# A change to a kernel

A Trainium2 kernel in raw Bass. Each change is traced through the code before it is run; then its result is given, and at the end why.

## The inputs

From the reference program:

~~~python
D_MODEL = 2048
BATCH = 1
SEQ = 256
DEPTH = 2
N_MIXERS = 2
HEAD_DIM = 64
N_HEADS = D_MODEL // HEAD_DIM
SWA_KV_HEADS = 8
SWA_GROUP = N_HEADS // SWA_KV_HEADS
WINDOW = 128
BLOCK = 128
ROPE_THETA = 500000.0
ROT_DIM = HEAD_DIM // 4
D_FF = int(math.ceil((8 * D_MODEL / 3) / 256) * 256)
N_SWA = (DEPTH + 1) // 2
N_FOX = DEPTH // 2
RMS_EPS = 1e-6
kernel_name = "hybrid_swa_sink_fox_swiglu_sandwich"
_drawn_inputs = setup_inputs
def setup_inputs(seed: int = 0) -> dict:
    key = jax.random.key(seed)
    ks = jax.random.split(key, 10)
    f32 = jnp.float32
    x = jax.random.normal(ks[0], (BATCH, SEQ, D_MODEL), f32)
    positions = jnp.broadcast_to(jnp.arange(SEQ, dtype=jnp.int32), (BATCH, SEQ)).astype(jnp.int32)
    norm_gains = 1.0 + 0.05 * jax.random.normal(ks[1], (DEPTH, 4, D_MODEL), f32)
    swa_in_dim = (N_HEADS + 2 * SWA_KV_HEADS) * HEAD_DIM
    swa_w_in = jax.random.normal(ks[2], (N_SWA, D_MODEL, swa_in_dim), f32) * D_MODEL ** -0.5
    swa_sinks = 0.5 * jax.random.normal(ks[3], (N_SWA, N_HEADS), f32)
    swa_w_out = jax.random.normal(ks[4], (N_SWA, N_HEADS * HEAD_DIM, D_MODEL), f32) * (N_HEADS * HEAD_DIM) ** -0.5
    fox_in_dim = 3 * N_HEADS * HEAD_DIM + N_HEADS
    fox_w_in = jax.random.normal(ks[5], (N_FOX, D_MODEL, fox_in_dim), f32) * D_MODEL ** -0.5
    fox_b_f = 2.0 + 0.5 * jax.random.normal(ks[6], (N_FOX, N_HEADS), f32)
    fox_w_out = jax.random.normal(ks[7], (N_FOX, N_HEADS * HEAD_DIM, D_MODEL), f32) * (N_HEADS * HEAD_DIM) ** -0.5
    ffn_w_gate_up = jax.random.normal(ks[8], (DEPTH, D_MODEL, 2 * D_FF), f32) * D_MODEL ** -0.5
    ffn_w_down = jax.random.normal(ks[9], (DEPTH, D_FF, D_MODEL), f32) * D_FF ** -0.5
    return {"x": x, "positions": positions, "norm_gains": norm_gains,
            "swa_w_in": swa_w_in, "swa_sinks": swa_sinks, "swa_w_out": swa_w_out,
            "fox_w_in": fox_w_in, "fox_b_f": fox_b_f, "fox_w_out": fox_w_out,
            "ffn_w_gate_up": ffn_w_gate_up, "ffn_w_down": ffn_w_down}
def setup_inputs(seed=0):
    import zlib
    import numpy as np
    out = dict(_drawn_inputs(seed))
    spreads = {}
    factors = {}
    for name, (base, spread) in spreads.items():
        noise = np.random.default_rng([zlib.crc32(name.encode()), seed]).standard_normal(out[name].shape)
        drawn = base * np.exp(spread * noise) if base else spread * noise
        out[name] = __import__('jax').numpy.asarray(drawn.astype(out[name].dtype))
    for name, factor in factors.items():
        out[name] = (out[name] * factor).astype(out[name].dtype)
    return out
~~~

## The kernel

This version passes the check below. Parts that the changes do not touch are left out, as marked.

~~~python
from contextlib import ExitStack
import concourse.bass as bass
import numpy as np
from concourse import mybir
from concourse.alu_op_type import AluOpType as ALU
F32 = mybir.dt.float32
F32R = mybir.dt.float32r
I32 = mybir.dt.int32
ACT = mybir.ActivationFunctionType
AX = mybir.AxisListType
P = 128
D = 2048
SEQ = 256
NT = SEQ // P
KT = D // P
CH = 512
NC_D = D // CH
DH = 64
NH = D // DH
GH = CH // DH
NG = NH // GH
KV = 8
D_FF = 5632
FG = D_FF // CH
ROT = DH // 4
HALF = ROT // 2
EPS = 1e-6
SCALE = DH ** -0.5
THETA = 500000.0
NEG = -1.0e30
LOWEST = -3.0e38
ON_PE = 1
UT = 16
STEPS = NT * UT
RING = 24
STAGE = 8
PAIR = 2
NSTAGE = STAGE // PAIR
LOOP_UNITS = 3
LT = LOOP_UNITS * UT
SWA_UNITS = 2 + NG
FOX_UNITS = 3 * NG
U_SWA = 0
U_SWA_OUT = U_SWA + SWA_UNITS
U_FFN = [U_SWA_OUT + NC_D, 0]
U_FOX = U_FFN[0] + 3 * FG
U_FOX_OUT = U_FOX + FOX_UNITS
U_FFN[1] = U_FOX_OUT + NC_D
U_END = U_FFN[1] + 3 * FG
STD = dict(scores={6: (0, 1), 22: (2, 3)},
           maxima={6: (0, 1), 8: (2, 3), 22: (4, 5), 24: (6, 7)},
           exps={7: 0, 8: 1, 10: 2, 11: 3, 23: 4, 24: 5, 26: 6, 27: 7},
           scaled={9: 0, 13: 1, 25: 2, 29: 3}, turned={},
           pv={36: (0, 1), 54: (2, 3)}, out={37: 0, 55: 1})
LAST = dict(scores={6: (0, 1), 24: (2,), 31: (3,)},
            maxima={6: (0, 1), 8: (2, 3), 24: (4, 5), 31: (6, 7)},
            exps={7: 0, 8: 1, 10: 2, 11: 3, 25: 4, 26: 5, 32: 6, 33: 7},
            scaled={10: 0, 14: 1, 28: 2, 35: 3},
            turned={15: 0, 17: 1, 19: 2, 21: 3, 31: 4, 33: 5, 38: 6, 40: 7},
            pv={26: (0, 1), 43: (2, 3)}, out={})
FOX = dict(scores={14: (0, 1), 34: (2, 3)},
           maxima={14: (0, 1), 20: (2, 3), 34: (4, 5), 40: (6, 7)},
           exps={15: 0, 16: 1, 21: 2, 22: 3, 35: 4, 36: 5, 41: 6, 42: 7},
           scaled={19: 0, 25: 1, 39: 2, 45: 3}, turned={},
           pv={49: (0,), 60: (1,), 69: (2,), 80: (3,)}, out={61: 0, 81: 1})
FOX_LAST = dict(scores={14: (0, 1), 34: (2, 3)},
                maxima={14: (0, 1), 16: (2, 3), 34: (4, 5), 36: (6, 7)},
                exps={15: 0, 16: 1, 18: 2, 19: 3, 35: 4, 36: 5, 38: 6, 39: 7},
                scaled={17: 0, 21: 1, 37: 2, 41: 3},
                turned={22: 0, 24: 1, 26: 2, 28: 3, 46: 4, 48: 5, 50: 6, 52: 7},
                pv={43: (0, 1), 60: (2, 3)}, out={})
QK_ATTENDED = 22
HP = GH // 2
X0_STEPS = {1: (22, 24, 26, 28), 2: (25, 27, 29, 31), 3: (22, 24, 26, 28)}
X0_REST_STEPS = {1: (24, 26, 28, 30), 2: (27, 29, 31, 32), 3: (24, 26, 28, 30)}
Y_GAIN_STEPS = {2: (23, 28, 30), 4: (23, 27)}
X_STEPS = {1: (8, 11, 14, 18), 2: (9, 12, 14, 18), 3: (8, 11, 14, 18)}
X_REST_STEPS = {1: (10, 13, 16, 20), 2: (10, 13, 15, 19), 3: (10, 13, 16, 20)}
FG_STEPS = dict(split=34, gate=42, copy=44, turn=46, z=48, exp=50, log=52, cumulate=56, read=57)
HIDDEN_TURNED = {(1, 17): (0, 0), (1, 19): (0, 1), (2, 1): (1, 0), (2, 3): (1, 1)}
HIDDEN_HI = {(1, 25): 0, (2, 5): 1}
HIDDEN_LO = {(1, 23): 0, (2, 5): 1}
HIDDEN_LO_LAST = {(1, 23): 0, (2, 9): 1}
Q = 32
KEYS_TURNED = (1, 4, 7, 10)
QUERIES_TURNED = (18, 20)
P_STORED = {12: 0, 16: 1, 28: 2, 32: 3}
P_LOADED = {24: 0, 28: 1, 40: 2, 44: 3}
EARLY_O = {20 + 2 * kp: kp for kp in range(4)}
LATE_O = {0: [(0, 1)], 2: [(1, 1)], 4: [(2, 1)], 5: [(3, 1)], 10: [(4, 0), (4, 1)], 25: [(5, 0), (5, 1)],
          28: [(6, 0), (6, 1)], 44: [(7, 0), (7, 1)]}
LATE_O_FOX = {0: [(0, 1)], 2: [(1, 1)], 4: [(2, 1)], 5: [(3, 1)], 8: [(4, 0), (4, 1)], 10: [(5, 0), (5, 1)],
              14: [(6, 0), (6, 1)], 34: [(7, 0), (7, 1)]}
OUT_PHASES = ((0, 0, 0, 8), (0, 1, 0, 8), (1, 0, 0, 8), (1, 1, 0, 8), (0, 0, 8, 12), (0, 1, 8, 12), (1, 0, 8, 12), (1, 1, 8, 12),
              (0, 0, 12, 16), (0, 1, 12, 16), (1, 0, 12, 16), (1, 1, 12, 16))
OUT_STEPS = [(c, t, j) for c, t, first, end in OUT_PHASES for j in range(first, end)]
OUT_TILES = [(c, j) for c, t, j in OUT_STEPS if t == 0]
def step_order(s, first=False):
    if first:
        return s // 4 % 2, s // 8 * 4 + s % 4
    return s // UT, s % UT
def transposes_in_order():
    number = {}
    def use(*key):
        number[key] = len(number)
    for u in range(SWA_UNITS + 1):
        if u in (1, 3, 4, 5, 6):
            use("qk", {1: 0}.get(u, u - 1), 1)
        if u in (0, 2, 3, 4, 5):
            use("qk", u, 0)
    for c in range(NG):
        use("qk", U_FOX + 3 * c + 1, 1)
    return number
TR = transposes_in_order()
TR_LOOP = TR[("qk", U_FOX + 7, 1)] - TR[("qk", U_FOX + 4, 1)]
def build(nc, x, positions, norm_gains, swa_w_in, swa_sinks, swa_w_out,
          fox_w_in, fox_b_f, fox_w_out, ffn_w_gate_up, ffn_w_down, out):
    with ExitStack() as ctx:
        def sb(name, shape, dt=F32):
            return ctx.enter_context(nc.sbuf_tensor(name, shape, dt))
        def sem(name):
            return ctx.enter_context(nc.semaphore(name))
        ring_hi = sb("ring_hi", [P, RING, CH], F32R)
        ring_lo = sb("ring_lo", [P, RING, CH], F32R)
        stage = sb("stage", [P, STAGE, CH])
        x_sb = sb("x_sb", [P, NT, D])
        a_hi = sb("a_hi", [P, KT, SEQ], F32R)
        a_lo = sb("a_lo", [P, KT, SEQ], F32R)
        ident = sb("ident", [P, P])
        mask = sb("mask", [P, 3, P])
        g_t = sb("g_t", [P, 2 * 4 * KT])
        rope_c = sb("rope_c", [P, NT, ROT])
        rope_s = sb("rope_s", [P, NT, ROT])
        sinks = sb("sinks", [P, NH])
        sinks_p = sb("sinks_p", [P, NH])
        b_f = sb("b_f", [P, NH])
        ones = sb("ones", [P, 1])
        inv_freq = sb("inv_freq", [P, HALF])
        half_pow = sb("half_pow", [P, 1])
        pos_i = sb("pos_i", [P, NT], I32)
        pos_f = sb("pos_f", [P, NT])
        ssq = sb("ssq", [P, NT, NC_D])
        xsq = sb("xsq", [P, NT])
        post_ms = sb("post_ms", [P, NT])
        post_r = sb("post_r", [P, NT])
        pre_ms = sb("pre_ms", [P, NT])
        pre_r = sb("pre_r", [P, NT])
        carrier = sb("carrier", [P, 1])
        row_mx = sb("row_mx", [P, GH, NT])
        neg_mx = sb("neg_mx", [P, GH, NT])
        den = sb("den", [P, GH, NT])
        rden = sb("rden", [P, GH, NT])
        KB = 1024
        arena = sb("arena", [P, 51 * 1024 // 4])
        base = arena.manual_sbuf_range[0] if arena.manual_sbuf_range else nc.lookup_mloc(arena).addr
        base = (base + 127) // 4096 * 4096 + 3968 if base % 4096 > 3968 else base // 4096 * 4096 + 3968
        def at(name, offset, shape, dt=F32):
            return nc.alloc_sbuf_tensor_at(name, shape, dt, offset=base + offset)
        o_t = at("o_t", 0, [P, KT, SEQ])
        stg = at("stg", 16 * KB, [P, NT, CH])
        v_sb = at("v_sb", 20 * KB, [P, NT, CH])
        k_t = at("k_t", 24 * KB, [P, GH // 2, SEQ])
        q_t = at("q_t", 28 * KB, [P, GH // 2, SEQ])
        prob = at("prob", 32 * KB, [P, 4, 3 * P + NT])
        prob_t = at("prob_t", 38 * KB + 256, [P, 4, 3 * P])
        cum_b = at("cum_b", 44 * KB + 256, [P, 4, SEQ])
        p_f = at("p_f", 38 * KB + 256, [P, 2, P // Q, 6, Q])
        p_blocks = at("p_blocks", 12 * KB, [P, P // Q, 6 * Q])
        first_prob_t = at("first_prob_t", 44 * KB + 768, [P, 4, 3 * P])
        first_blocks = [at("first_blocks0", 13 * KB, [P, P // Q, 6 * Q]), at("first_blocks1", 10 * KB, [P, P // Q, 6 * Q])]
        y_sb = at("y_sb", 16 * KB, [P, NT, D])
        g_b = at("g_b", 32 * KB, [P, D])
        h_hi = at("h_hi", 0, [P, 4, SEQ], F32R)
        h_lo = at("h_lo", 4 * KB, [P, 4, SEQ], F32R)
        h_sb = at("h_sb", 8 * KB, [P, NT, CH])
        h_t = at("h_t", 12 * KB, [P, 4, SEQ])
        diag = at("diag", 40 * KB, [P, P])
        ssq_end = at("ssq_end", 41 * KB, [P, NC_D + 1])
        fg_raw = at("fg_raw", 0, [P, KT, NH])
        fg_hl = at("fg_hl", 2 * KB, [P, KT, 2, NH], F32R)
        fg_hi, fg_lo = fg_hl[:, :, 0], fg_hl[:, :, 1]
        tri = at("tri", 6 * KB, [P, P])
        fz = at("fz", 7 * KB, [P, 6, NT, NH])
        z_t = at("z_t", 9 * KB, [2 * NH, SEQ])
        cum_t = at("cum_t", 10 * KB, [NH, SEQ])
        rope_tmp = at("rope_tmp", 44 * KB + 256, [P, GH, ROT])
        gains_in = at("gains_in", 0, [P, P])
        trig = at("trig", 1 * KB, [P, 8, NT, HALF])
        bank = [ctx.enter_context(nc.psum_tensor(f"bank{b}", [P, CH], F32)) for b in range(8)]
        main = bank[0:4]
        o_ps, tr_ps = bank[2], bank[3]
        gate_ps = bank[4:6]
        pt_ps = bank[6]
        xt_ps = bank[6:8]
        x_ps = [bank[b] for b in (6, 7, 4, 5)]
        x_loaded = [sem(f"x_loaded{n}") for n in range(NT * NC_D)]
        gains_loaded, pos_loaded, sinks_loaded, bf_loaded, sinks_turned = (
            sem(n) for n in ("gains_loaded", "pos_loaded", "sinks_loaded", "bf_loaded", "sinks_turned"))
        consts_made, gains_tr, gains_made, trig_step, rope_made = (sem(n) for n in ("consts_made", "gains_tr", "gains_made", "trig_step", "rope_made"))
        ident_made, rope_part = sem("ident_made"), sem("rope_part")
        raw_loaded = [sem(f"raw_loaded{k}") for k in range(NSTAGE)]
        hi_ready, lo_ready, tile_used = sem("hi_ready"), sem("lo_ready"), sem("tile_used")
        proj_done, proj_read, roped = sem("proj_done"), sem("proj_read"), sem("roped")
        tr_done, tr_read, qk_turned = sem("tr_done"), sem("tr_read"), sem("qk_turned")
        scored, row_maxed, maxed, exped = sem("scored"), sem("row_maxed"), sem("maxed"), sem("exped")
        pt_done, pt_read, pv_done = sem("pt_done"), sem("pt_read"), sem("pv_done")
        sink_set, den_inverted, normed, o_read = (sem(n) for n in ("sink_set", "den_inverted", "normed", "o_read"))
        ot_hi = [sem(f"ot_hi{t}") for t in range(NT)]
        ot_lo = [sem(f"ot_lo{t}") for t in range(NT)]
        gate_done, gate_read, up_done, hidden = sem("gate_done"), sem("gate_read"), sem("up_done"), sem("hidden")
        ht_done, ht_last, ht_hi, ht_lo = sem("ht_done"), sem("ht_last"), sem("ht_hi"), sem("ht_lo")
        down_done, y_added, y_squared = sem("down_done"), sem("y_added"), sem("y_squared")
        gb_loaded, post_sum, post_mean, post_rstd = sem("gb_loaded"), sem("post_sum"), sem("post_mean"), sem("post_rstd")
        y_gained, x_new = sem("y_gained"), sem("x_new")
        x_sum = sem("x_sum")
        x_squared, pre_mean, pre_rstd = sem("x_squared"), sem("pre_mean"), sem("pre_rstd")
        xt_done, xt_hi, xt_lo = sem("xt_done"), sem("xt_hi"), sem("xt_lo")
        fg_loaded, fg_hi_made, fg_lo_made, fg_done = sem("fg_loaded"), sem("fg_hi_made"), sem("fg_lo_made"), sem("fg_done")
        zt_read, z_done, z_summed = sem("zt_read"), sem("z_done"), sem("z_summed")
        fz_dve, fz_act, tri_made, cum_done, cum_made, cum_stored = (sem(n) for n in ("fz_dve", "fz_act", "tri_made", "cum_done", "cum_made", "cum_stored"))
        cum_loaded = [sem(f"cum_loaded{k}") for k in range(4)]
        fg_scaled = sem("fg_scaled")
        biased, stored = sem("biased"), sem("stored")
        p_turned, p_stored, pv_pair = sem("p_turned"), sem("p_stored"), sem("pv_pair")
        p_loaded = [sem(f"p_loaded{k}") for k in range(2)]
        first_turned = sem("first_turned")
        first_stored, first_loaded = ([sem(f"first_{name}{k}") for k in range(2)] for name in ("stored", "loaded"))
        diag_made, pe_summed, pe_read, pe_stored = sem("diag_made"), sem("pe_summed"), sem("pe_read"), sem("pe_stored")
        cum_dram = nc.dram_tensor("cum_scratch", (NH, SEQ), F32, kind="Internal").ap()
        p_dram = [nc.dram_tensor(f"p_scratch{m}", (P, 6 * P), F32, kind="Internal").ap() for m in range(HP)]
        first_dram = [nc.dram_tensor(f"first_scratch{m}", (P, 6 * P), F32, kind="Internal").ap() for m in range(HP)]
        def weights(u, i, pr):
            def cols(w, first, row=0):
                return w[row + pr * PAIR * P:row + (pr + 1) * PAIR * P, bass.ds(first, CH)].rearrange("(k p) n -> p k n", p=P)
            n_out, kp = out_chunk(u), pr
            if n_out is not None and n_out < 2:
                n_out, j = OUT_TILES[UT * n_out + PAIR * pr]
                kp = j // PAIR
            if u < U_SWA_OUT:
                c = u - U_SWA
                return cols(swa_w_in[0], D + CH * c if c < 2 else CH * (c - 2))
            if u < U_FFN[0]:
                G, half = divmod(kp, 2)
                w = swa_w_out[0][CH * G:CH * (G + 1), bass.ds(CH * n_out, CH)]
                return [w[row:row + PAIR * DH].rearrange("(m d) n -> d m n", d=DH)
                        for row in (PAIR * DH * half, CH // 2 + PAIR * DH * half)]
            if u < U_FOX or u >= U_FFN[1]:
                layer = 0 if u < U_FOX else 1
                g, part = divmod(u - U_FFN[layer], 3)
                g = g + i
                if part < 2:
                    return cols(ffn_w_gate_up[layer], g * CH + part * D_FF)
                n, k = divmod(pr, 2)
                return ffn_w_down[layer][bass.ds(g * CH + k * PAIR * P, PAIR * P), n * CH:(n + 1) * CH].rearrange(
                    "(k p) n -> p k n", p=P)
            if u < U_FOX_OUT:
                c, part = divmod(u - U_FOX, 3)
                return cols(fox_w_in[0], c * CH + (D, 0, 2 * D)[part] + i * CH)
            return fox_w_out[0][kp * PAIR * P:(kp + 1) * PAIR * P, bass.ds(CH * n_out, CH)].rearrange("(k p) n -> p k n", p=P)
        def loads_before(pair):
            turn = pair // NSTAGE + 1
            in_halves = min(max(turn - U_SWA_OUT * UT // STAGE, 0), NC_D * UT // STAGE)
            return 16 * (turn + in_halves)
        def gain_row(u):
            if u < U_SWA_OUT:
                return 0
            if U_FOX <= u < U_FOX_OUT:
                return 4
            for layer in range(2):
                if U_FFN[layer] <= u < U_FFN[layer] + 3 * FG and (u - U_FFN[layer]) % 3 < 2:
                    return 4 * layer + 2
            return None
        def mixer_unit(u):
            return u - U_SWA if u < U_FFN[0] else SWA_UNITS + NC_D + u - U_FOX
        def wait_stg_turned(eng, u, i, t):
            if u <= U_FOX:
                if u > 0:
                    eng.wait_ge(tr_done, TR[("qk", 5 if u == U_FOX else 0 if u == 2 else u - 1, t)] + 1)
                return
            c, part = divmod(u - U_FOX, 3)
            if part == 0 and t == 1:
                eng.wait_ge(tr_done, TR[("qk", u - 2, 1)] + 1 + TR_LOOP * i)
            else:
                eng.wait_ge(qk_turned, 2 * c + part + 2 * i)
        def tok(t):
            return slice(t * P, (t + 1) * P)
        def col(n):
            return slice(n * CH, (n + 1) * CH)
        def half(h):
            first = (NC_D - 1) * CH + h * CH // 2
            return slice(first, first + CH // 2)
        def whole_program(loop, unit):
            def looped(u, n):
                with loop(n) as i:
                    for part in range(LOOP_UNITS):
                        unit(u + part, i)
            def straight(first, last):
                for u in range(first, last):
                    unit(u, 0)
# ... lines 300 to 306 left out
        def ffn_part(u):
            for layer in range(2):
                if U_FFN[layer] <= u < U_FFN[layer] + 3 * FG:
                    return (layer, *divmod(u - U_FFN[layer], 3))
            return None
        def attended(u):
            if 3 <= u <= 6:
                return u - 3
            if U_FOX <= u < U_FOX_OUT and (u - U_FOX) % 3 == 2:
                return NG + (u - U_FOX) // 3
            return None
        def groups(u, s):
            for v, at_step in ((u - 2, s + 2 * STEPS), (u - 1, s + STEPS), (u, s)):
                G = attended(v)
                if G is not None:
                    tables = (STD, LAST) if G < NG else (FOX, FOX_LAST)
                    yield G, tables[(G + 1) % NG == 0], at_step
        def score_bank(G, h):
            m, a = divmod(h, 2)
            if G == NG - 1 and m >= 2:
                return bank[(5, 7)[a]]
            return bank[((3, 5), (4, 7))[m % 2][a]]
        def out_bank(u, t):
            if u == 1:
                return main[2 + t]
            return bank[3 + t] if out_chunk(u) == 1 else main[t]
        def turn_bank(u, t):
            return bank[4] if (u, t) == (0, 1) else pt_ps
        def columns(t, sink=False):
            first = t * (P + 1)
            return slice(first, first + (t + 1) * P + sink)
        def outputs_read(G, half):
            return 2 * (G - G // NG) + half
        def head_outputs(kp, t):
            if kp // 2 == NG - 1:
                return o_ps[:, :].rearrange("p (k m) -> p k m", k=2)[:, :, tok(t)]
            return o_t[:, 2 * kp:2 * kp + 2, tok(t)]
        def head_slot(G, m, a):
            return 2 * m + a
        def turned_by_dma(G):
            return (G + 1) % NG != 0
        def p_number(G, j):
            return GH * (G // NG) + j
        def turned_columns(G):
            return first_prob_t if G < NG else prob_t
        def holds_qk(u):
            return u in (0, 2, 3, 4, 5)
        def qk_transposed(u, s):
            if u <= 1:
                return [(0, t) for t in range(NT) if (u, s) == (1, 14 + 6 * t)]
            found = []
            if u < U_FOX and holds_qk(u) and s == (24 if attended(u) is None else QK_ATTENDED):
                found.append((u, 0))
            if s == 4 and (holds_qk(u - 1) and not is_v(u) or u >= U_FOX and is_v(u)):
                found.append((u - 1, 1))
            return found
        def qk_copied(u, s):
            late = attended(u) is not None
            return [(v, t) for v, t in qk_transposed(u, s) if t or not late] + [(v, t) for v, t in qk_transposed(u, s - 1) if not t and late]
        def is_v(u):
            return u == 1 or (U_FOX <= u < U_FOX_OUT and (u - U_FOX) % 3 == 2)
        def out_chunk(u):
            if U_SWA_OUT <= u < U_FFN[0]:
                return u - U_SWA_OUT
            if U_FOX_OUT <= u < U_FFN[1]:
                return u - U_FOX_OUT
            return None
        def turned_on_pe(g, t):
            return g == FG - 1 and t == 1
        def hidden_transposed(g, t):
            if turned_on_pe(g, t):
                return xt_ps[t][:, :].rearrange("p (k m) -> p k m", k=4)
            return h_t[:, :, tok(t)]
        def wait_transposed(eng, layer, g, i, t):
            if turned_on_pe(g, t):
                eng.wait_ge(ht_last, layer + 1)
            else:
                eng.wait_ge(ht_done, 2 * (layer * FG + g) - layer + t + 1 + 2 * i)
        def wait_swept(eng, u, i, t, n=0):
            ffn = ffn_part(u)
            if t == 1 and out_chunk(u) == 0:
                eng.wait_ge(tile_used, UT * u + 28)
            elif t == 1:
                eng.wait_ge(tile_used, UT * u + (4 * (n + 1) if ffn and ffn[2] == 2 else UT) + LT * i)
            elif ffn is None:
                eng.wait_ge(proj_done, mixer_unit(u) + 1 + LOOP_UNITS * i)
            elif ffn[2] < 2:
                eng.wait_ge((gate_done, up_done)[ffn[2]], ffn[0] * FG + ffn[1] + 1 + i)
            else:
                eng.wait_ge(down_done, NC_D * (ffn[0] * FG + ffn[1]) + n + 1 + NC_D * i)
        def x_part(b, t, q):
            k = NT * q + t if b == 0 else NC_D * t + q
            return NT * NC_D * b + k, x_ps[k % NC_D]
        def y_gain_count(b, t, q):
            k = NT * q + t if b % 2 else NC_D * t + q
            return 8 * (b - 1) + k + 1
        pt_before, qk_before = {}, {}
        for u in range(U_FFN[1]):
            for s in range(STEPS):
                for G, when, at_step in groups(u, s):
                    if at_step in when["turned"]:
                        qk_before[G, when["turned"][at_step]] = len(pt_before)
                for v, t in qk_transposed(u, s):
                    pt_before[v, t] = len(qk_before)
        ENDS = {U_FFN[0] - 1: 1, U_FOX - 1: 2, U_FFN[1] - 1: 3, U_END - 1: 4}
        block = ctx.enter_context(nc.Block())
        @block.sync
        def _(sp):
            def load_x(t, q):
                sp.dma_start(x_sb[:, t, col(q)], x[0, tok(t), col(q)]).then_inc(x_loaded[2 * q + t], 16)
            def store_probabilities(G, m):
                sp.wait_ge(first_turned, HP * G + m + 1)
                if G > 0:
                    sp.wait_ge(first_loaded[m % 2], 64 * (2 * (G - 1) + m // 2 + 1))
                sp.dma_start(first_dram[m], first_blocks[m % 2][:, :, :].rearrange("p b r -> p (b r)")).then_inc(first_stored[m % 2], 16)
            def load_probabilities(G, m):
                sp.wait_ge(first_stored[m % 2], 16 * (2 * G + m // 2 + 1))
                if G > 0 or m > 1:
                    sp.wait_ge(pv_done, 2 * G + m // 2)
                blocks = first_dram[m].rearrange("(a j) (b r) -> b j a r", a=P // Q, b=P // Q)
                for b in range(P // Q):
                    sp.dma_start(p_f[Q * b:Q * (b + 1), m % 2, :, :, :].rearrange("p a n i -> p a (n i)"), blocks[b]).then_inc(first_loaded[m % 2], 16)
            def carry_probabilities(u, pr):
                v, s = (u - 1, 4 * pr - 12) if pr > 2 else (u - 2, 4 * pr + 20)
                for G in range(NG - 1):
                    at_step = STEPS * (v - 3 - G) + s
                    if at_step in P_STORED:
                        store_probabilities(G, P_STORED[at_step])
                    if at_step in P_LOADED:
                        load_probabilities(G, P_LOADED[at_step])
            def unit(u, i):
                for pr in range(UT // PAIR):
# ... lines 439 to 470 left out
        def _(act):
# ... lines 472 to 486 left out
            def x_heads(b, t, q):
                n, ps = x_part(b, t, q)
                act.wait_ge(xt_done, n + 1)
                nc.scalar.activation(a_hi[:, 4 * q:4 * q + 4, tok(t)],
                                     ps[:, :].rearrange("p (k m) -> p k m", k=4), ACT.Identity).then_inc(xt_hi, 1)
            def x_squares(b, t):
                act.wait_ge(xt_done, x_part(b, t, NC_D - 1)[0] + 1)
                nc.scalar.activation(y_sb[:, t, :], x_sb[:, t, :], ACT.Square, accum_out=xsq[:, t:t + 1]).then_inc(x_squared, 1)
            def chunk_squares(t, q):
                nc.scalar.activation(y_sb[:, t, col(q)], x_sb[:, t, col(q)], ACT.Square,
                                     accum_out=ssq[:, t, q:q + 1]).then_inc(x_squared, 1)
# ... lines 498 to 519 left out
            def exponentials(G, i, j):
                n = GH * G + j
                act.wait_ge(maxed, n + 1 + GH * i)
                sink = G < NG
                if sink:
                    act.wait_ge(sink_set, HP * G + j // 2 + 1)
                b = j % 4
                for t in range(NT):
                    cols = columns(t, sink)
                    last = nc.scalar.activation(prob[:, b, cols], prob[:, b, cols], ACT.Exp, bias=neg_mx[:, j, t:t + 1],
                                                accum_out=den[:, j, t:t + 1])
                last.then_inc(exped, 1)
            def read_probabilities(G, i, j):
                act.wait_ge(pt_done, p_number(G, j) + 1)
                nc.scalar.activation(turned_columns(G)[:, j % 4, :], pt_ps[:, 0:3 * P], ACT.Identity).then_inc(pt_read, 1)
            def read_output(G, i, g4):
                act.wait_ge(pv_done, 2 * G + g4 + 1 + 2 * i)
                first = 4 * (G % NG) + 2 * g4 + 4 * i
                nc.scalar.activation(o_t[:, bass.ds(first, 2), :], o_ps[:, :].rearrange("p (k m) -> p k m", k=2),
                                     ACT.Identity).then_inc(o_read, 1)
            def o_heads(layer, kp, t):
                G, g4 = divmod(kp, 2)
                if G == NG - 1:
                    act.wait_ge(pv_done, 2 * (NG * layer + G) + g4 + 1)
                else:
                    act.wait_ge(o_read, outputs_read(NG * layer + G, g4) + 1)
                wait_swept(act, (U_SWA_OUT, U_FOX_OUT)[layer] - 1, 0, t)
                nc.scalar.activation(a_hi[:, 2 * kp:2 * kp + 2, tok(t)], head_outputs(kp, t), ACT.Identity).then_inc(ot_hi[t], 1)
            def forget_gate(s):
                if s == FG_STEPS["split"]:
                    act.wait_ge(fg_scaled, 1)
                    nc.scalar.activation(fg_hi, fg_raw[:, :, :], ACT.Identity).then_inc(fg_hi_made, 1)
                if s == FG_STEPS["exp"]:
                    act.wait_ge(fz_dve, 2)
                    nc.scalar.activation(fz[:, 2], fz[:, 1], ACT.Exp).then_inc(fz_act, 1)
                    act.wait_ge(fz_act, 1)
                    nc.scalar.activation(fz[:, 3], fz[:, 2], ACT.Ln, bias=1.0).then_inc(fz_act, 1)
            def unit(u, i):
                ffn = ffn_part(u)
                for s in range(STEPS):
                    if s == 0 and u > 1 and ffn_part(u - 1) is None and out_chunk(u - 1) != 0:
                        read_projection(u - 1, i, 1)
                    if u == 0 and s in (4, 10):
                        read_projection(0, i, s // 10)
                    if u + 1 in (U_SWA_OUT, U_FOX_OUT) and s in EARLY_O:
                        o_heads(0 if u < U_FOX else 1, EARLY_O[s], 0)
                    if ffn is None:
                        n = out_chunk(u)
                        if n in (0, 1):
                            for kp, t in (LATE_O if u < U_FOX else LATE_O_FOX).get(STEPS * n + s, ()):
                                o_heads(0 if u < U_FOX else 1, kp, t)
                            if n == 1 and s in (20, 24):
                                read_projection(u - 1, i, (s - 20) // 4)
# ... lines 573 to 578 left out
                    for G, when, at_step in groups(u, s):
                        if at_step in when["turned"]:
                            read_probabilities(G, i, when["turned"][at_step])
                        if at_step in when["exps"]:
                            exponentials(G, i, when["exps"][at_step])
# ... lines 584 to 618 left out
            def squares_of_y(b, t, n):
                f = (b // 2) * FG - 1
                act.wait_ge(y_added, 8 * f + 4 * t + n + 1)
                to = ssq_end[:, n:n + 1] if (b, t) == (4, 1) else ssq[:, t, n:n + 1]
                nc.scalar.activation(main[n][:, :], y_sb[:, t, col(n)], ACT.Square, accum_out=to).then_inc(y_squared, 1)
# ... lines 624 to 647 left out
        def _(dve):
            def rest_tile(u, i, j):
                n = u * UT + j
                dve.wait_ge(hi_ready, n + 1 + LT * i)
                row = gain_row(u)
                src, hi, lo = stage[:, n % STAGE, :], ring_hi[:, n % RING, :].bitcast(F32), ring_lo[:, n % RING, :]
                if row is None:
                    nc.vector.tensor_tensor(lo, src, hi, ALU.subtract).then_inc(lo_ready, 1)
                else:
                    nc.vector.scalar_tensor_tensor(out=lo, in0=src, scalar=g_t[:, row * KT + j:row * KT + j + 1], in1=hi,
                                                   op0=ALU.mult, op1=ALU.subtract).then_inc(lo_ready, 1)
            def x_rests(b, t, q):
                n, ps = x_part(b, t, q)
                dve.wait_ge(xt_hi, n + 1)
                hi = a_hi[:, 4 * q:4 * q + 4, tok(t)].bitcast(F32)
                nc.vector.tensor_tensor(a_lo[:, 4 * q:4 * q + 4, tok(t)], ps[:, :].rearrange("p (k m) -> p k m", k=4),
                                        hi, ALU.subtract).then_inc(xt_lo, 1)
            def x_mean(b, t):
                if b == 0:
                    dve.wait_ge(x_squared, NT * NC_D)
                    nc.vector.tensor_reduce(xsq[:, t:t + 1], ssq[:, t, :], AX.X, ALU.add).then_inc(x_sum, 1)
                    dve.wait_ge(x_sum, t + 1)
                else:
                    dve.wait_ge(x_squared, NT * NC_D + NT * (b - 1) + t + 1)
                nc.vector.tensor_scalar(pre_ms[:, t:t + 1], xsq[:, t:t + 1], 1.0 / D, EPS, ALU.mult, ALU.add).then_inc(pre_mean, 1)
            def y_mean(b, t):
                if b % 2:
                    dve.wait_ge(proj_read, 2 * mixer_unit((U_FFN[0] if b == 1 else U_FFN[1]) - 1) + t + 1)
                else:
                    dve.wait_ge(y_squared, 8 * (b // 2 - 1) + 4 * t + (5 if (b, t) == (4, 1) else 4))
                src = ssq_end[:, :] if (b, t) == (4, 1) else ssq[:, t, :]
                nc.vector.tensor_reduce(post_ms[:, t:t + 1], src, AX.X, ALU.add).then_inc(post_sum, 1)
                dve.wait_ge(post_sum, 2 * (b - 1) + t + 1)
                nc.vector.tensor_scalar(post_ms[:, t:t + 1], post_ms[:, t:t + 1], 1.0 / D, EPS, ALU.mult, ALU.add).then_inc(post_mean, 1)
            def y_gain(b, t, q):
                dve.wait_ge(gb_loaded, 16 * b)
                if b % 2:
                    dve.wait_ge(proj_read, 2 * mixer_unit((U_FFN[0] if b == 1 else U_FFN[1]) - NC_D + q) + t + 1)
                else:
                    dve.wait_ge(y_squared, 8 * (b // 2 - 1) + 4 * t + q + (2 if (b, t, q) == (4, 1, 3) else 1))
                nc.vector.tensor_tensor(y_sb[:, t, col(q)], y_sb[:, t, col(q)], g_b[:, col(q)], ALU.mult).then_inc(y_gained, 1)
            def residual_sum(b, t, q):
                if q == 0:
                    dve.wait_ge(post_rstd, 2 * (b - 1) + t + 1)
                dve.wait_ge(y_gained, y_gain_count(b, t, q))
                nc.vector.scalar_tensor_tensor(out=x_sb[:, t, col(q)], in0=y_sb[:, t, col(q)], scalar=post_r[:, t:t + 1],
                                               in1=x_sb[:, t, col(q)], op0=ALU.mult, op1=ALU.add).then_inc(x_new, 1)
            def read_transposed(u, i, t):
                n = TR[("qk", u, t)]
                dve.wait_ge(tr_done, n + 1 + TR_LOOP * i)
                dst = k_t if u == 0 else q_t
                nc.vector.tensor_copy(dst[:, :, tok(t)], turn_bank(u, t)[:, :].rearrange("p (k m) -> p k m", k=GH // 2)).then_inc(tr_read, 1)
            def turn_keys(u, i, a):
                if a == 0:
                    dve.wait_ge(proj_read, 2 * mixer_unit(u) + 2 + 6 * i)
                for b in range(P // Q):
                    src = stg[Q * a:Q * (a + 1), :, :].rearrange("p t (k b j) -> p t k b j", k=4, j=Q)[:, :, :, b, :]
                    dst = k_t[Q * b:Q * (b + 1), :, :].rearrange("p k (t a i) -> p t k a i", t=NT, i=Q)[:, :, :, a, :]
                    last = nc.vector.transpose(dst, src)
                if a == P // Q - 1:
                    last.then_inc(qk_turned, 1)
            def turn_queries(u, i, half):
                if half == 0:
                    dve.wait_ge(proj_read, 2 * mixer_unit(u) + 1 + 6 * i)
                for a in (2 * half, 2 * half + 1):
                    for b in range(P // Q):
                        src = stg[Q * a:Q * (a + 1), 0, :].rearrange("p (k b j) -> p k b j", k=4, j=Q)[:, :, b, :]
                        last = nc.vector.transpose(q_t[Q * b:Q * (b + 1), :, Q * a:Q * (a + 1)], src)
                if half == 1:
                    last.then_inc(qk_turned, 1)
            def turn_probabilities(G, i, m):
                dve.wait_ge(normed, GH * G + 2 * m + 2 + GH * i)
                if G < NG:
                    blocks, turned = first_blocks[m % 2], first_turned
                    if 2 * G + m // 2 > 0:
                        dve.wait_ge(first_stored[m % 2], 16 * (2 * G + m // 2))
                else:
                    blocks, turned = p_blocks, p_turned
                    n = HP * (G - NG) + m
                    if n > 0:
# ... lines 728 to 731 left out
                nc.vector.transpose(blocks[:, :, 2 * Q:6 * Q].rearrange("p b (h t i) -> p h t b i", t=2, i=Q),
                                    pair[:, :, columns(1)].rearrange("p h (t b j) -> p h t b j", t=2, j=Q)).then_inc(turned, 1)
            def masked_max(G, i, j):
                n = GH * G + j
# ... lines 736 to 758 left out
            def normalise(G, i, m):
                dve.wait_ge(exped, GH * G + 2 * m + 2 + GH * i)
                pair = slice(2 * m, 2 * m + 2)
                nc.vector.reciprocal(rden[:, pair, :], den[:, pair, :]).then_inc(den_inverted, 1)
                dve.wait_ge(den_inverted, HP * G + m + 1 + HP * i)
                for a in range(2):
                    j = 2 * m + a
                    p = prob[:, j % 4, :]
                    for t in range(NT):
                        last = nc.vector.tensor_scalar(p[:, columns(t)], p[:, columns(t)], rden[:, j, t:t + 1], None, ALU.mult)
                    last.then_inc(normed, 1)
            def o_rests(layer, kp, t):
                dve.wait_ge(ot_hi[t], 8 * layer + kp + 1)
                if kp // 2 == NG - 1 and t == 0:
                    dve.wait_ge(ot_hi[1], 8 * layer + kp + 1)
                nc.vector.tensor_tensor(a_lo[:, 2 * kp:2 * kp + 2, tok(t)], head_outputs(kp, t),
                                        a_hi[:, 2 * kp:2 * kp + 2, tok(t)].bitcast(F32), ALU.subtract).then_inc(ot_lo[t], 1)
            def forget_gate(s):
                if s == FG_STEPS["split"] - 4:
# ... lines 778 to 804 left out
            def read_cumulated():
                dve.wait_ge(cum_done, 1)
                dve.wait_ge(z_done, 1)
                nc.vector.tensor_scalar(cum_t[:, :], gate_ps[0][0:NH, 0:SEQ], -1.0 / SCALE, None, ALU.mult).then_inc(cum_made, 1)
            def unit(u, i):
                ffn = ffn_part(u)
                for s in range(STEPS):
# ... lines 812 to 842 left out
                    if ffn is None:
                        for v, t in qk_copied(u, s):
                            read_transposed(v, i, t)
                        if u + 1 in (U_SWA_OUT, U_FOX_OUT) and s in EARLY_O:
                            o_rests(0 if u < U_FOX else 1, EARLY_O[s], 0)
                        if n in (0, 1):
                            for kp, t in (LATE_O if u < U_FOX else LATE_O_FOX).get(STEPS * n + s, ()):
                                o_rests(0 if u < U_FOX else 1, kp, t)
                        if U_FOX <= u < U_FOX_OUT:
                            part = (u - U_FOX) % 3
# ... lines 853 to 891 left out
            def turn_hidden(layer, g, i, t, half):
                if half == 0:
                    dve.wait_ge(hidden, 2 * (layer * FG + g) + t + 1 + 2 * i)
                for a in (2 * half, 2 * half + 1):
                    for b in range(P // Q):
                        src = h_sb[Q * a:Q * (a + 1), t, :].rearrange("p (k b j) -> p k b j", k=4, j=Q)[:, :, b, :]
                        last = nc.vector.transpose(h_t[Q * b:Q * (b + 1), :, P * t + Q * a:P * t + Q * (a + 1)], src)
                if half == 1:
                    last.then_inc(ht_done, 1)
# ... lines 901 to 1002 left out
            def rstd(src, dst, t, meaned, count, done):
                pool.wait_ge(meaned, count)
                nc.gpsimd.tensor_tensor(dst[:, t:t + 1], src[:, t:t + 1], half_pow[:, :], ALU.pow).then_inc(done, 1)
            def post(b, t):
                rstd(post_ms, post_r, t, post_mean, 2 * (b - 1) + t + 1, post_rstd)
# ... lines 1008 to 1024 left out
            def set_sinks(G, m):
                h = GH * G + 2 * m
                if h >= 4:
                    pool.wait_ge(exped, h - 2)
                b = 2 * m % 4
                nc.gpsimd.tensor_copy(prob[:, b:b + 2, P:3 * P + NT:2 * P + 1],
                                      sinks_p[:, h:h + 2].unsqueeze(2).to_broadcast([P, 2, NT])).then_inc(sink_set, 1)
            def load_cum(c, j):
                pool.dma_start(cum_b[:, j % 4, :], cum_dram[GH * c + j:GH * c + j + 1, :].to_broadcast([P, SEQ])).then_inc(
                    cum_loaded[j % 4], 16)
            def store_probabilities(c, m):
                pool.wait_ge(p_turned, HP * c + m + 1)
                pool.dma_start(p_dram[m], p_blocks[:, :, :].rearrange("p b r -> p (b r)")).then_inc(p_stored, 16)
            def load_probabilities(c, m):
                pool.wait_ge(p_stored, 16 * (HP * c + m + 1))
                if m < 2:
                    pool.wait_ge(pv_done, 2 * (NG + c))
                elif m == 2:
                    pool.wait_ge(pv_pair, 2 * c + 1)
                else:
                    pool.wait_ge(pv_done, 2 * (NG + c) + 1)
                blocks = p_dram[m].rearrange("(a j) (b r) -> b j a r", a=P // Q, b=P // Q)
                for b in range(P // Q):
                    pool.dma_start(p_f[Q * b:Q * (b + 1), m % 2, :, :, :].rearrange("p a n i -> p a (n i)"), blocks[b]).then_inc(p_loaded[m % 2], 16)
# ... lines 1049 to 1064 left out
            def load_gains(b):
                layer, which = divmod(b - 1, 2)
                pool.dma_start(g_b[:, :], norm_gains[layer, 2 * which + 1, :].partition_broadcast(P)).then_inc(gb_loaded, 16)
# ... lines 1068 to 1125 left out
        def _(pe):
            def product(dst, hi_a, lo_a, hi_w, lo_w, start, stop):
                nc.tensor.matmul(dst, hi_a, hi_w, start=start, stop=False)
                nc.tensor.matmul(dst, hi_a, lo_w, start=False, stop=False)
                return nc.tensor.matmul(dst, lo_a, hi_w, start=False, stop=stop)
            def transpose_x(b, t, q):
                n, ps = x_part(b, t, q)
                if b == 0:
                    pe.wait_ge(x_loaded[n], 16)
                else:
                    pe.wait_ge(x_new, 8 * (b - 1) + 4 * t + q + 1)
                if n >= 4:
                    pe.wait_ge(xt_lo, n - 3)
                for k in range(4):
                    last = nc.tensor.transpose(ps[:, k * P:(k + 1) * P], x_sb[:, t, col(q)][:, k * P:(k + 1) * P], ident[:, :])
                last.then_inc(xt_done, 1)
            def free_tr(n, i):
                if n >= 1:
                    pe.wait_ge(tr_read, n + TR_LOOP * i)
# ... lines 1145 to 1173 left out
            def transpose_p(G, i, j):
                n = GH * G + j
                pe.wait_ge(normed, n + 1 + GH * i)
                if p_number(G, j):
                    pe.wait_ge(pt_read, p_number(G, j))
                pe.wait_ge(tr_read, qk_before[G, j])
                for k in range(3):
                    last = nc.tensor.transpose(pt_ps[:, k * P:(k + 1) * P], prob[:, j % 4, k * P + (k > 0):][:, 0:P], ident[:, :])
                last.then_inc(pt_done, 1)
# ... lines 1183 to 1212 left out
            def qk_unit(G):
                return 2 + G if G < NG else U_FOX + 3 * (G - NG) + 1
            def hidden_transposes(f, t):
                pe.wait_ge(hidden, 2 * f + t + 1)
                for k in range(4):
                    last = nc.tensor.transpose(xt_ps[t][:, k * P:(k + 1) * P], h_sb[:, t, k * P:(k + 1) * P], ident[:, :])
                last.then_inc(ht_last, 1)
            def forget_gate():
                pe.wait_ge(fg_lo_made, 1)
                for k in range(KT):
                    if k > 0:
                        nc.tensor.matmul(gate_ps[0][0:NH, 0:SEQ], fg_hi[:, k - 1, :], a_lo[:, k - 1, :], start=False, stop=False)
                    if k == KT - 1:
                        nc.tensor.matmul(gate_ps[0][0:NH, 0:SEQ], fg_hi[:, k, :], a_lo[:, k, :], start=False, stop=False)
                    last = nc.tensor.matmul(gate_ps[0][0:2 * NH, 0:SEQ], fg_hl[:, k, :, :], a_hi[:, k, :], start=k == 0, stop=k == KT - 1)
                last.then_inc(fg_done, 1)
            def transpose_gates():
                pe.wait_ge(zt_read, 1)
                for t in range(NT):
                    last = nc.tensor.transpose(gate_ps[1][:, t * 2 * NH:(t + 1) * 2 * NH], z_t[:, tok(t)], ident[0:2 * NH, 0:2 * NH])
                last.then_inc(z_done, 1)
            def cumulate():
                pe.wait_ge(fz_dve, 3)
                pe.wait_ge(tri_made, 2)
                dst = gate_ps[0]
                nc.tensor.matmul(dst[0:NH, 0:P], fz[:, 4, 0, :], tri[:, :], start=True, stop=True)
                nc.tensor.matmul(dst[0:NH, P:SEQ], fz[:, 4, 0, :], ones[:, :].to_broadcast([P, P]), start=True, stop=False)
                nc.tensor.matmul(dst[0:NH, P:SEQ], fz[:, 4, 1, :], tri[:, :], start=False, stop=True).then_inc(cum_done, 1)
            def input_block(u, t, j):
                b = {0: 0, U_FFN[0]: 1, U_FOX: 2, U_FFN[1]: 3}.get(u)
                if b is not None and j % 4 == 0:
                    pe.wait_ge(xt_lo, x_part(b, t, j // 4)[0] + 1)
                if out_chunk(u) in (0, 1) and j % 2 == 0:
                    pe.wait_ge(ot_lo[t], 8 * (0 if u < U_FOX else 1) + j // 2 + 1)
# ... lines 1247 to 1282 left out
            def unit(u, i):
                ffn = ffn_part(u)
                down = ffn is not None and ffn[2] == 2
                for s in range(STEPS):
# ... lines 1287 to 1315 left out
                    for G, when, at_step in groups(u, s):
                        for m in when["pv"].get(at_step, ()):
                            times_v(G, i, m)
                        if at_step in when["turned"]:
                            transpose_p(G, i, when["turned"][at_step])
                    if ffn is None:
                        for v, t in qk_transposed(u, s):
# ... lines 1323 to 1340 left out
            def keep_busy(n):
                for _ in range(n):
                    nc.tensor.matmul(o_ps[:, 0:P], ident[:, :], ident[:, :], start=True, stop=True)
# ... lines 1344 to 1354 left out
INPUTS = ["x", "positions", "norm_gains", "swa_w_in", "swa_sinks", "swa_w_out", "fox_w_in", "fox_b_f", "fox_w_out",
          "ffn_w_gate_up", "ffn_w_down"]
def kernel(**inputs):
    import concourse.bacc as bacc
    from concourse.bass_utils import run_bass_kernel_spmd
    nc = bacc.Bacc("TRN2", target_bir_lowering=False, num_devices=1, dynamic_dma_scratch_size=8192)
    arrays = {name: np.ascontiguousarray(inputs[name]) for name in INPUTS}
    handles = [nc.dram_tensor(name, a.shape, mybir.dt.from_np(a.dtype), kind="ExternalInput").ap() for name, a in arrays.items()]
    result = nc.dram_tensor("out", arrays["x"].shape, F32, kind="ExternalOutput").ap()
    build(nc, *handles, result)
    return run_bass_kernel_spmd(nc, [arrays], core_ids=[0]).results[0]["out"]
~~~

## The check

Each version is built for the chip and then run in the instruction-level simulator with its race detector on. The run must end, and the outputs must be finite and agree with the reference within bounds. A version can fail by a data race, a semaphore race, a deadlock, NaN or inf, wrong values, a read of memory that it has not written, or a refusal by the build. The simulator fills memory that was never written with NaN and refuses most reads of bytes that still belong to an earlier tile. The race detector takes semaphore waits and drains, with what follows from them, as order. Queue order serves between TensorE's matmuls and transposes, except in the row-tile case below; on another engine it does not order a compute instruction's write after an earlier compute instruction's read, whatever the distance. It also counts as data races, when nothing orders them, two engines on one PSUM bank and 32-partition quadrant, reads included; two matmuls from different row tiles of one tiling mode into one bank and quadrant; and two Pool instructions in which different Q7 cores both read or both write the same 16 partitions, the cores being counted from each operand's start partition. A wait on an engine's compute instruction covers its earlier compute instructions. Most reads of SBUF or PSUM bytes last written under another tensor's name are refused, padding included.

## Change 1, to the kernel above

~~~diff
--- before.py
+++ after.py
@@ -51,13 +51,13 @@
            maxima={6: (0, 1), 8: (2, 3), 22: (4, 5), 24: (6, 7)},
            exps={7: 0, 8: 1, 10: 2, 11: 3, 23: 4, 24: 5, 26: 6, 27: 7},
            scaled={9: 0, 13: 1, 25: 2, 29: 3}, turned={},
-           pv={36: (0, 1), 54: (2, 3)}, out={37: 0, 55: 1})
+           pv={42: (0, 1), 60: (2, 3)}, out={43: 0, 61: 1})
 LAST = dict(scores={6: (0, 1), 24: (2,), 31: (3,)},
             maxima={6: (0, 1), 8: (2, 3), 24: (4, 5), 31: (6, 7)},
             exps={7: 0, 8: 1, 10: 2, 11: 3, 25: 4, 26: 5, 32: 6, 33: 7},
             scaled={10: 0, 14: 1, 28: 2, 35: 3},
-            turned={15: 0, 17: 1, 19: 2, 21: 3, 31: 4, 33: 5, 38: 6, 40: 7},
-            pv={26: (0, 1), 43: (2, 3)}, out={})
+            turned={15: 0, 17: 1, 19: 2, 21: 3, 33: 4, 35: 5, 38: 6, 40: 7},
+            pv={31: (0, 1), 45: (2, 3)}, out={})
 FOX = dict(scores={14: (0, 1), 34: (2, 3)},
            maxima={14: (0, 1), 20: (2, 3), 34: (4, 5), 40: (6, 7)},
            exps={15: 0, 16: 1, 21: 2, 22: 3, 35: 4, 36: 5, 41: 6, 42: 7},
@@ -85,13 +85,14 @@
 KEYS_TURNED = (1, 4, 7, 10)
 QUERIES_TURNED = (18, 20)
 P_STORED = {12: 0, 16: 1, 28: 2, 32: 3}
-P_LOADED = {24: 0, 28: 1, 40: 2, 44: 3}
-EARLY_O = {20 + 2 * kp: kp for kp in range(4)}
-LATE_O = {0: [(0, 1)], 2: [(1, 1)], 4: [(2, 1)], 5: [(3, 1)], 10: [(4, 0), (4, 1)], 25: [(5, 0), (5, 1)],
-          28: [(6, 0), (6, 1)], 44: [(7, 0), (7, 1)]}
+P_LOADED = {20: 0, 24: 1, 40: 2, 44: 3}
+EARLY_O = {20: 0, 22: 1, 24: 2, 30: 3}
+LATE_O = {0: [(0, 1)], 2: [(1, 1)], 4: [(2, 1)], 5: [(3, 1)], 14: [(4, 0), (4, 1)], 30: [(5, 0), (5, 1)],
+          33: [(6, 0), (6, 1)], 46: [(7, 0), (7, 1)]}
 LATE_O_FOX = {0: [(0, 1)], 2: [(1, 1)], 4: [(2, 1)], 5: [(3, 1)], 8: [(4, 0), (4, 1)], 10: [(5, 0), (5, 1)],
               14: [(6, 0), (6, 1)], 34: [(7, 0), (7, 1)]}
-OUT_PHASES = ((0, 0, 0, 8), (0, 1, 0, 8), (1, 0, 0, 8), (1, 1, 0, 8), (0, 0, 8, 12), (0, 1, 8, 12), (1, 0, 8, 12), (1, 1, 8, 12),
+OUT_PHASES = ((0, 0, 0, 8), (0, 1, 0, 8), (1, 0, 0, 8), (1, 1, 0, 8),
+              (0, 0, 8, 10), (0, 1, 8, 10), (1, 0, 8, 10), (1, 1, 8, 10), (0, 0, 10, 12), (0, 1, 10, 12), (1, 0, 10, 12), (1, 1, 10, 12),
               (0, 0, 12, 16), (0, 1, 12, 16), (1, 0, 12, 16), (1, 1, 12, 16))
 OUT_STEPS = [(c, t, j) for c, t, first, end in OUT_PHASES for j in range(first, end)]
 OUT_TILES = [(c, j) for c, t, j in OUT_STEPS if t == 0]
~~~

### Trace

1. The diff, hunk by hunk.
 - `STD`: pv moves 36→42 and 54→60, out 37→43 and 55→61. Touches `o_ps` (bank 2), `p_f`, `o_t`, `pv_done`, `o_read`.
 - `LAST`: heads 4 and 5 turn at 33 and 35; pv moves to 31 and 45. Touches `pt_ps` (bank 6), `first_prob_t`, `o_ps`, `pt_done`, `pt_read`.
 - `P_LOADED`: pair 0 at 20, pair 1 at 24. Touches the sync queue order, `p_f`, `first_loaded`.
 - `EARLY_O`: kp 3 moves from 26 to 30; used by both layers.
 - `LATE_O`: kp 4 at 14, kp 5 at 30, kp 6 at 33, kp 7 at 46. Touches `a_hi`, `a_lo`, `ot_hi`, `ot_lo`.
 - `OUT_PHASES`: j 8..11 splits into 8..9 and 10..11. Touches `OUT_STEPS`, `OUT_TILES`, weight order, banks 0, 1, 3, 4.

2. Constants: `U_SWA_OUT` = 6, `STEPS` = 32. `attended` gives G=0..3 in units 3..6. For G=2 (unit 5), pv at 42 and 60 falls in unit 6 at steps 10 and 28, outputs at 11 and 29. For G=3 (unit 6), pv falls at unit 6 step 31 and unit 7 step 13. No step reaches 96, so `groups` still visits them all.

3. Does a moved pv read probabilities already overwritten by the early loads? `load_probabilities` has `if G > 0 or m > 1: sp.wait_ge(pv_done, 2 * G + m // 2)`. G=0 m=0 needs no wait; G=1 m=0 waits for 2, both halves of G=0; G=2 m=2 waits for 5. So `p_f[:, m % 2]` is rewritten only after its readers complete. That same wait closes the overwrite.

4. Can the sync queue hang there? By `carry_probabilities`, at_step 20 is served at sync unit 5+G, pr 0 (`4 * pr + 20`, v = u-2). It waits for G-1's pv at 60, which is step 28 of unit 3+G on TensorE. Formerly the load at 24 met a pv at 22, so the sync queue now really stops.
 - Take G=1: sync stands at unit 6 pr 0 and waits for `pv_done` 2, at unit 4 step 28. All weights through unit 5 have been issued. TensorE needs only unit 4's tiles.
 - That pv also needs G=0's pairs 2 and 3, loaded at 40 and 44, which are sync unit 5 pr 5 and pr 6. Both precede unit 6 pr 0.
 - Could rounding on ScalarE stop first and hold TensorE? The ring has 24 slots. Relative to unit 4, tile 24+j can enter only after tile j is used at step 16+j. The first unloaded tile is 32 at the earliest, wanted after step 24. The printed TensorE work after the scores of step 22 up to step 28 needs no later ScalarE or VectorE product; the previous output was read at step 11.
 - G=2: sync unit 7 pr 0 against unit 5 step 28, with weights through unit 6 issued. The same numbers hold, so there is no cycle.

5. The load of m=2 at 40 now precedes pv at 42. For G=2, sync is at unit 7 pr 5 and waits for `pv_done` 5, from unit 6 step 10. Tiles relative to unit 6 are issued at least up to number 26. Up to step 10 rounding can reach only tile 26, since tile 0 is freed at step 8, tile 1 at 9, tile 2 at 10. The pv needs pairs 0 and 1 of G=2, loaded at sync unit 7 pr 0 and pr 1. No cycle here either.

6. Does moving load 0 earlier, and load 1 ahead of store 2, disturb counts? The sync order is store 0 (12), store 1 (16), load 0 (20), load 1 (24), store 2 (28), store 3 (32), load 2, load 3. Load 0 of G waits `first_stored[0]` ≥ 16*(2G+1), with only store 0 of this G newly issued, so no other increment can fill it. Load 2 adds its 64 only after `pv_done`, hence after load 0 was consumed. The Trainium skill's DMA page warns that two transfers in flight on one semaphore can satisfy a wait early; that overlap does not arise between load 0 and load 2.

7. `LAST` slots. `first_prob_t[:, j % 4, :]` for head 4 overwrites slot 0, read by pv of pairs 0 and 1, now at 31. The ScalarE write waits on `pt_done` of a transpose issued at 33, after that pv on TensorE. The Trainium skill's TensorE page states that matmuls start and complete in program order, so the reads are over. Head 5 at 35 is alike. Had head 4 stayed at 31, the margin would rest on in-step order: the loop issues pv before `transpose_p`. The old numbering kept pv 26 before 31, so the relation is preserved.

8. Producers: heads 4 and 5 normalise at 28, before 33 and 35; heads 6 and 7 at 35, before 38 and 40; pv at 45 follows 40. `qk_before` is recomputed from the tables, and unit 7 has no query or key transpose, so its counts stay right.

9. `LATE_O` on ScalarE. kp 4 at 14 waits `o_read` ≥ 5, produced at unit 6 step 11. kp 5 at 30 waits 6, produced at 29. kp 6 at 33 waits `pv_done` ≥ 7, from TensorE at 31. kp 7 at 46 waits 8, from 45. Every producer precedes. kp 6 is read from bank 2 by both engines; `o_rests` waits `ot_hi[1]` as well when t is 0, so the reads do not meet in one bank.
 How `times_v` frees `o_ps` is left out; step order gives output read 29 → pv 31, and kp 6 rests 33 → pv 45, so wherever it waits the producer precedes.

10. `EARLY_O` kp 3 at unit 5 step 30 waits `o_read` ≥ 4; G=1's second output is read at step 29. t=0 of the sweep is done by then. `ot_hi` counts stay in kp order 0..7 for each t. For fox, kp 3 belongs to a group finished units earlier.

11. `OUT_STEPS` by hand: 0–31 as before; 32–39 are j 8, 9 for (c, t) in turn; 40–47 j 10, 11; 48–63 unchanged. TensorE waits kp 4 at 32 (rests at 14), kp 5 at 40 (rests at 30), kp 6 at 48 (33), kp 7 at 50 (46). Fox: kp 5 at 10 and kp 7 at 34 precede too.

12. Weights: `OUT_TILES[UT * n_out + PAIR * pr]` now gives (0,8), (1,8), (0,10), (1,10) at positions 16, 18, 20, 22; each pair stays contiguous, and `kp = j // PAIR` is 4, 4, 5, 5. Chunk 0's last tile is at position 27, so `UT * u + 28` in `wait_swept` still holds. Each (c, t) sum has its own bank, so finer interleaving cannot clear another sum's bits; the TensorE sweep lines are left out.

13. Aliases: `first_blocks1` spans 10–13 KB, over `o_t` kp 5 (10–12 KB). That output is written after the pv that needed the block's store and load, so ordered. `y_sb` chunk 0 t=1 at 24–26 KB covers `k_t`; it is read out at unit 7 steps 20 and 24, after all scores. `v_sb` (20–24 KB) meets only chunks 2 and 3 of t=0, after pv at 45. `g_b` (32–40 KB) covers `prob` and the front of `p_f`; its pool position is left out, yet `prob` is still read by transposes at 40, later than the moved pv at unit 6 step 28, so any wait covering those transposes covers it.

14. Weighing: every moved consumer keeps its producer ahead, data reuse is guarded by `pv_done` and `pt_done`, and tile counts agree. The riskiest change is the sync queue waiting at 20 for a pv at 28; it costs waiting but closes because weights through the following unit are already issued. The forecast is a pass, with residual risk in the unseen waits.

Verdict before the run: it passes the check (chance of passing: 79 in 100).

### Result

The version passed the check.

## Why change 1 passed

A near version failed with a data race:

~~~text
RaceCondition: Single-core race (core 0)
WRITE(first_prob_t_59) without proper synchronization with prior op READ(first_prob_t_59) which is PE instruction #890, but this WRITE is only synchronized with PE instructions through #883.
Prior Instruction I-9375 :  PE Matmult wait:S[pt_read]>=1 out=[dt.float32@bank2_set:[[512, 64], [1, 256]]] in=[dt.float32@first_prob_t_59_set:[[1536, 128], [1, 256]], dt.float32@v_sb_51_set+384:[[1024, 128], [1, 64]]] start_tensor_calc=True stop_tensor_calc=False tile_size=(128, 64) tile_position=(0, 0) 
[cut]
~~~

From that version to this one:

~~~diff
--- before.py
+++ after.py
@@ -57,6 +57,6 @@
             exps={7: 0, 8: 1, 10: 2, 11: 3, 25: 4, 26: 5, 32: 6, 33: 7},
             scaled={10: 0, 14: 1, 28: 2, 35: 3},
-            turned={15: 0, 17: 1, 19: 2, 21: 3, 31: 4, 33: 5, 38: 6, 40: 7},
-            pv={33: (0, 1), 45: (2, 3)}, out={})
+            turned={15: 0, 17: 1, 19: 2, 21: 3, 33: 4, 35: 5, 38: 6, 40: 7},
+            pv={31: (0, 1), 45: (2, 3)}, out={})
 FOX = dict(scores={14: (0, 1), 34: (2, 3)},
            maxima={14: (0, 1), 20: (2, 3), 34: (4, 5), 40: (6, 7)},
@@ -89,5 +89,5 @@
 EARLY_O = {20: 0, 22: 1, 24: 2, 30: 3}
 LATE_O = {0: [(0, 1)], 2: [(1, 1)], 4: [(2, 1)], 5: [(3, 1)], 14: [(4, 0), (4, 1)], 30: [(5, 0), (5, 1)],
-          35: [(6, 0), (6, 1)], 46: [(7, 0), (7, 1)]}
+          33: [(6, 0), (6, 1)], 46: [(7, 0), (7, 1)]}
 LATE_O_FOX = {0: [(0, 1)], 2: [(1, 1)], 4: [(2, 1)], 5: [(3, 1)], 8: [(4, 0), (4, 1)], 10: [(5, 0), (5, 1)],
               14: [(6, 0), (6, 1)], 34: [(7, 0), (7, 1)]}
~~~

The easiest break is the reuse of `first_prob_t` slot 0 by the last sliding-window group. `turned_columns(G)[:, j % 4, :]` gives head 4 the slot that holds head 0. ScalarE's write in `read_probabilities` waits only on `pt_done`, so it covers TensorE only through head 4's transposes.

In this version `pv={31: (0, 1), 45: (2, 3)}` stands before `turned` 33. The reads of slot 0 are queued ahead of those transposes, and the wait covers them. The check states that a wait on an engine's compute instruction covers its earlier compute instructions, and the Trainium skill's TensorE page has matmuls complete in program order. The kernel before the change was protected likewise, by pv 26 before 31.

The near version had head 4 at 31 and pv at 33. Its message reports a write to `first_prob_t_59` synchronised with TensorE only through #883, while the prior read is #890, a pv matmul reading `first_prob_t_59` with no column offset, hence slot 0. The writer is not named; it is likely head 4's copy. Head 5, at 33, is transposed after that step's pv, because the loop issues `times_v` first. The `LATE_O` shift from 35 to 33 for kp 6 follows the earlier pv.

The trace in hindsight. The forecast was right. Step 7 decided it: it names slot 0, the `pt_done` wait and pv 31 ahead of head 4 at 33, the very relation the near version broke. The recounts hold: sync loads at unit 5+G pr 0, G=1's second output at unit 5 step 29, `o_read` 5 and 6, `pv_done` 7 and 8, output tiles 16 to 22, and chunk 0's last tile at 27.

Steps 4 and 5 rested on left-out rounding and unit lines, step 9 on the left-out `times_v`, step 13 on the unseen pool position of `g_b`. The pass settles these doubts for the simulator: no deadlock and no race there. Nothing was run on a chip.

To carry over. When a step table moves a consumer of a rotating slot, check that the consumer is issued before the instruction whose semaphore releases the slot's next writer; of the work on that instruction's engine, a wait on it covers nothing issued after it.
